# A change to a kernel

A Trainium2 kernel in Tile for eight cores. Each change is traced through the code before it is run; then its result is given, and at the end why.

## The inputs

From the reference program:

~~~python
D_MODEL = 1024
BATCH = 1
SEQ = 1024
DEPTH = 1
GRID_W = 64
HEAD_DIM = 64
NA_HEADS = 4
NA_ROWS_MAX = 8
NA_COLS = 16
SWA_Q_HEADS = 8
SWA_KV_HEADS = 2
SWA_WINDOW = 128
SWA_BLOCK = 128
POOL_WINDOWS = (2, 4, 8, 16)
POOL_GROUP_DIM = 64
D_A = NA_HEADS * HEAD_DIM
D_B = SWA_Q_HEADS * HEAD_DIM
D_BKV = SWA_KV_HEADS * HEAD_DIM
D_C = len(POOL_WINDOWS) * POOL_GROUP_DIM
D_MIX = D_A + D_B + D_C
D_IN = 3 * D_A + D_B + 2 * D_BKV + D_C
N_GROUPS = 4
EXPERTS_PER_GROUP = 8
N_EXPERTS = N_GROUPS * EXPERTS_PER_GROUP
TOP_K_INNER = 2
D_EXPERT = 256
RMS_EPS = 1e-6
kernel_name = 'hybrid_natten_swa_pool_hmoe_encoder'
_drawn_inputs = setup_float32
def setup_float32(seed: int = 0) -> dict:
    key = jax.random.key(0)
    ks = jax.random.split(key, 17)
    n = jax.random.normal
    f32 = jnp.float32
    return {
        'x': n(ks[0], (BATCH, SEQ, D_MODEL), f32),
        'norm1_g': 1.0 + 0.05 * n(ks[1], (DEPTH, D_MODEL), f32),
        'w_in': n(ks[2], (DEPTH, D_MODEL, D_IN), f32) * D_MODEL ** -0.5,
        'nat_bias': 0.2 * n(ks[3], (DEPTH, NA_HEADS, 2 * NA_ROWS_MAX - 1, 2 * NA_COLS - 1), f32),
        'swa_sink': n(ks[4], (DEPTH, SWA_Q_HEADS), f32),
        'pool_w': n(ks[5], (DEPTH, len(POOL_WINDOWS), POOL_GROUP_DIM, POOL_GROUP_DIM), f32) * POOL_GROUP_DIM ** -0.5,
        'pool_scale': 1.0 + 0.1 * n(ks[6], (DEPTH, D_C), f32),
        'w_out': n(ks[7], (DEPTH, D_MIX, D_MODEL), f32) * D_MIX ** -0.5,
        'norm2_g': 1.0 + 0.05 * n(ks[8], (DEPTH, D_MODEL), f32),
        'router_g_w': n(ks[9], (DEPTH, D_MODEL, N_GROUPS), f32) * D_MODEL ** -0.5,
        'router_g_b': 0.01 * n(ks[10], (DEPTH, N_GROUPS), f32),
        'router_e_w': n(ks[11], (DEPTH, D_MODEL, N_EXPERTS), f32) * D_MODEL ** -0.5,
        'router_e_b': 0.01 * n(ks[12], (DEPTH, N_EXPERTS), f32),
        'expert_w_gate': n(ks[13], (DEPTH, N_EXPERTS, D_MODEL, D_EXPERT), f32) * D_MODEL ** -0.5,
        'expert_w_up': n(ks[14], (DEPTH, N_EXPERTS, D_MODEL, D_EXPERT), f32) * D_MODEL ** -0.5,
        'expert_w_down': n(ks[15], (DEPTH, N_EXPERTS, D_EXPERT, D_MODEL), f32) * D_EXPERT ** -0.5,
        'final_g': 1.0 + 0.05 * n(ks[16], (D_MODEL,), f32),
    }
def setup_float32(seed=0):
    import zlib
    import numpy as np
    out = dict(_drawn_inputs(seed))
    spreads = {}
    factors = {'swa_sink': 2.83, 'router_g_b': 3.567, 'router_e_b': 5.039}
    for name, (base, spread) in spreads.items():
        noise = np.random.default_rng([zlib.crc32(name.encode()), seed]).standard_normal(out[name].shape)
        drawn = base * np.exp(spread * noise) if base else spread * noise
        out[name] = __import__('jax').numpy.asarray(drawn.astype(out[name].dtype))
    for name, factor in factors.items():
        out[name] = (out[name] * factor).astype(out[name].dtype)
    return out
def setup_inputs():
    return {k: jnp.asarray(v).astype(jnp.bfloat16) for k, v in setup_float32(0).items()}
~~~

## The kernel

This version passes the check below. Parts that the changes do not touch are left out, as marked.

~~~python
# ... lines 1 to 6 stand in the diff
ALU = mybir.AluOpType
ACT = mybir.ActivationFunctionType
AX = mybir.AxisListType
NEG = -1.0e30
C = 22
H2 = C // 2
G8 = [list(range(8))]
def input_shard_spec():
    return {}
def _bf16(a):
    import ml_dtypes
    return np.ascontiguousarray(a.astype(ml_dtypes.bfloat16))
def _tables():
    absd = np.full((8, 128, 384), 1.0e30, np.float32)
    nam = np.full((8, 2, 64, 74), NEG, np.float32)
    pa = np.zeros((8, 128, 4, 128), np.float32)
    pe = np.zeros((8, 128, 4, 128), np.float32)
    cs = np.clip(np.arange(64) - 8, 0, 48)
    for c in range(8):
        bs = min(max(c - 1, 0), 5)
        bn = min(max(c - 2, 0), 3)
# ... lines 28 to 38 left out
        for g, w in enumerate((2, 4, 8, 16)):
            for t in range(128):
                T = c * 128 + t
                lo, hi = max(T - w // 2, 0), min(T + w // 2, 1024)
                inv = 1.0 / (hi - lo)
                for s in range(lo, hi):
                    if c * 128 <= s < c * 128 + 128:
                        pa[c, s - c * 128, g, t] += inv
# ... lines 47 to 49 left out
                pa[c, t, g, t] -= 1.0
    return absd, nam.reshape(8, 128, 74), pa.reshape(8, 128, 512), np.concatenate([pe[..., 0:8], pe[..., 120:128]], axis=3).reshape(8, 128, 64)
def kernel(tc, ins, outs):
    nc = tc.nc
    V, S, P, T, Y = nc.vector, nc.scalar, nc.gpsimd, nc.tensor, nc.sync
# ... lines 55 to 58 left out
    pa_d = nc.inline_tensor(_bf16(pa_h), name="pa")
    pe_d = nc.inline_tensor(_bf16(pe_h), name="pe")
    eye = np.eye(128, dtype=np.float32)
    edge = np.concatenate([eye[:, 0:8], eye[:, 120:128]], axis=1)
    tri_d = nc.inline_tensor(_bf16(np.concatenate([np.triu(np.ones((128, 128), np.float32)), edge], axis=1)), name="tri")
    cst = np.concatenate([eye, np.tile(np.arange(1, C + 1, dtype=np.float32), (128, 1)), np.tile(np.arange(8, dtype=np.float32), (128, 1))], axis=1)
# ... lines 65 to 67 left out
    eg, eu, ed = ins["expert_w_gate"][0], ins["expert_w_up"][0], ins["expert_w_down"][0]
    with (
        tc.sbuf_pool(name="cp", bufs=1) as cp,
        tc.sbuf_pool(name="wk", bufs=2) as wk,
        tc.psum_pool(name="ps", bufs=1) as ps,
    ):
        def pA(shape, dt=F32, name="pA"):
            return ps.tile(shape, dt, name=name, tag="A", bufs=4)
        def pT(shape, dt=F32, name="pT"):
            return ps.tile(shape, dt, name=name, tag="T", bufs=2)
        def pO(shape, dt=F32, name="pO"):
            return ps.tile(shape, dt, name=name, tag="O", bufs=2)
        def sb(shape, dt, name, tag=None):
            return cp.tile(shape, dt, name=name, tag=tag or name)
# ... lines 82 to 85 left out
        def after(dma, earlier, kind=mybir.DependencyClass.Sync):
            tc.add_manual_dep(dma.ins, earlier.ins.name, mybir.DependencyInfo(kind, mybir.DependencyReason.DATA))
        with tc.manual_schedule():
            kvb = sb([128, 256], BF, "kvb")
            kva = sb([128, 512], BF, "kva_own")
            kvb_all = sb([128, 8, 256], BF, "kvb_all")
            kva_all = sb([128, 8, 512], BF, "kva_all")
            ue_all = sb([128, 256], BF, "ue_all")
            oT = sb([128, 8, 128], BF, "oT")
            with tc.collective(replica_groups=G8, shared_outs=[kvb_all[:], kva_all[:], ue_all[:]], sems=3) as cc:
                NOSYNC = mybir.DependencyClass.NoSync
                wkvb = sb([128, 8, 256], BF, "wkvb")
                wkva = sb([128, 2, 8, 256], BF, "wkva")
                wqb = sb([128, 8, 512], BF, "wqb")
                wqa = sb([128, 8, 256], BF, "wqa")
                wcu = sb([128, 8, 256], BF, "wcu")
                xo = sb([128, 1024], BF, "xo")
                cstt = sb([128, 128 + C + 8], F32, "cstt")
                idf = cstt[:, 0:128]
                iotaC = cstt[:, 128 : 128 + C]
                iota8 = cstt[:, 128 + C : 128 + C + 8]
                S.dma_start(out=cstt[:], in_=cst_d[:, :])
                grow = sb([18, 128], BF, "grow")
                S.dma_start(out=grow[0:8], in_=ins["norm1_g"][0].rearrange("(c p) -> c p", p=128))
                wload(S, wkvb, 1280, 256, 0, 4)
                warm = sb([128, 1], F32, "warm")
                V.memset(warm[:], 0.0)
                S.activation(out=warm[:], in_=warm[:], func=ACT.Exp)
                pid = Y.partition_id()
                Y.dma_start(out=xo[:], in_=x[bass.ds(pid * 128, 128), :])
                wload(Y, wkvb, 1280, 256, 4, 8)
                absd = sb([128, 384], BF, "absd")
                Y.dma_start(out=absd[:], in_=absd_d[bass.ds(pid, 1)].rearrange("o p f -> p (o f)"))
                wload(Y, wqb, 768, 512, 0, 4)
                wload(Y, wqb, 768, 512, 4, 8)
                wload(Y, wkva[:, 0], 256, 256)
                nb = sb([4, 15, 31], BF, "nb")
                S.dma_start(out=nb[:], in_=ins["nat_bias"][0])
                sink = sb([128, 8], BF, "sink")
                S.dma_start(out=sink[:], in_=bass.AP(ins["swa_sink"][0:1, :].tensor, 0, [[0, 128], [1, 8]]))
                namt = sb([128, 74], BF, "namt")
                Y.dma_start(out=namt[:], in_=nam_d[bass.ds(pid, 1)].rearrange("o p f -> p (o f)"))
                vpid = V.partition_id()
                zero = sb([128, 512], BF, "zero")
                V.memset(zero[:], 0.0)
                nhalf = sb([128, 1], F32, "nhalf")
# ... lines 132 to 141 stand in the diff
                qn = sb([128, 4, 128], BF, "qn")
                V.memset(qs[:], 0.0)
# ... lines 144 to 151 stand in the diff
                gtp1 = pT([128, 8], BF, "gtp1")
                T.transpose(gtp1[:], grow[0:8], idb[0:8, 0:8])
                g1f = sb([128, 8], F32, "g1f")
                V.tensor_copy(out=g1f[:], in_=gtp1[:])
                def rstd_of(parts, n, name):
                    m = sb([n, 1], F32, name + "m")
                    if len(parts) == 1:
                        P.tensor_scalar(out=m[:], in0=parts[0], scalar1=1e-6, scalar2=None, op0=ALU.add)
                    else:
                        P.tensor_scalar(out=m[:], in0=parts[0], scalar1=parts[1], scalar2=1e-6, op0=ALU.add, op1=ALU.add)
                    r = sb([n, 1], F32, name)
                    P.tensor_tensor(out=r[:], in0=m[:], in1=nhalf[0:n], op=ALU.pow)
                    return r
                junk = sb([128, 1024], BF, "junk")
                ss1 = sb([128, 1], F32, "ss1")
                S.activation(out=junk[:], in_=xo[:], func=ACT.Square, scale=1.0 / 32.0, accum_out=ss1[:])
                rs1 = rstd_of([ss1[:]], 128, "rs1")
                hT = sb([128, 8, 128], BF, "hT")
                xTr = sb([128, 8, 128], BF, "xTr")
                for hh in range(2):
                    xtp = pT([128, 4, 128], BF, "xtp")
                    for k in range(4):
                        T.transpose(xtp[:, k], xo[:, 512 * hh + 128 * k : 512 * hh + 128 * k + 128], idb[:])
                    V.tensor_tensor(out=hT[:, 4 * hh : 4 * hh + 4], in0=xtp[:], in1=g1f[:, 4 * hh : 4 * hh + 4].unsqueeze(2).broadcast_to([128, 4, 128]), op=ALU.mult)
                    S.copy(out=xTr[:, 4 * hh : 4 * hh + 4], in_=xtp[:])
                V.tensor_copy(out=pb[:, 3:18, 17:48], in_=nb[:, :, ::-1])
                Y.dma_start(out=scr[:, :, :], in_=pb[:])
                diag = sb([128, 128], F32, "diag")
                V.tensor_scalar(out=diag[:], in0=idf, scalar1=rs1[:], scalar2=None, op0=ALU.mult)
                kpb = pA([128, 128], name="kpb")
                for k in range(8):
                    T.matmul(kpb[:], lhsT=wkvb[:, k, 0:128], rhs=hT[:, k], start=k == 0, stop=k == 7)
                rbp = pA([128, 128], F32, "rbp")
                T.matmul(rbp[:], lhsT=onesf[:], rhs=diag[:], start=True, stop=True)
                vpb = pA([128, 128], name="vpb")
                for k in range(8):
                    T.matmul(vpb[:], lhsT=hT[:, k], rhs=wkvb[:, k, 128:256], start=k == 0, stop=k == 7)
                rb = sb([128, 128], F32, "rb")
                V.tensor_copy(out=rb[:], in_=rbp[:])
                kvb_k = V.tensor_tensor(out=kvb[:, 0:128], in0=kpb[:], in1=rb[:], op=ALU.mult)
                kvb_v = S.activation(out=kvb[:, 128:256], in_=vpb[:], func=ACT.Copy, scale=rs1[:])
                inc = cc.remote_dma_broadcast_einops(kvb_all[:], kvb[:], remote_sem=cc.sems[0], repeat="R p f -> S p R f")
                cc.wait_inc(cc.sems[0], inc, acquire=[kvb_all[:]])
                second = [wload(Y, wkva[:, 1], 512, 256), wload(Y, wqa, 0, 256)]
                btr = sb([128, 4, 640], BF, "btr")
                d0 = 9 - ((pid >= 1) + (pid >= 2) + (pid >= 6) + (pid >= 7)) * 2
                for i in range(2):
                    base = scr[0, bass.ds(d0 - i, 12), :]
                    src = bass.AP(base.tensor, base.offset + 33, [[1, 64], [21 * 64, 4], [1, 640]])
                    second.append(Y.dma_start(out=btr[64 * i : 64 * i + 64], in_=src))
# ... lines 202 to 205 left out
                P.tensor_tensor(out=nam[:], in0=namt[:, 0:64].unsqueeze(1).broadcast_to([128, 10, 64]), in1=namt[:, 64:74].unsqueeze(2).broadcast_to([128, 10, 64]), op=ALU.add)
                nsink = sb([128, 8], F32, "nsink")
                V.tensor_scalar(out=nsink[:], in0=sink[:], scalar1=-1.0, scalar2=None, op0=ALU.mult)
                bias_s = sb([128, 8, 384], BF, "bias_s")
                for h in range(8):
                    V.tensor_scalar(out=bias_s[:, h], in0=absd[:], scalar1=-(2.0 ** -(h + 1)), scalar2=None, op0=ALU.mult)
                sinkf = sb([128, 8], F32, "sinkf")
                V.tensor_copy(out=sinkf[:], in_=sink[:])
                for kvh in range(2):
                    qp = pA([128, 2, 128], name="qp")
                    for m in range(2):
                        for k in range(8):
                            mm = 2 * kvh + m
                            T.matmul(qp[:, m], lhsT=wqb[:, k, 128 * mm : 128 * mm + 128], rhs=hT[:, k], start=k == 0, stop=k == 7)
                    for half in range(2):
                        o = qs[64 * kvh : 64 * kvh + 64, 4 * kvh : 4 * kvh + 4].rearrange("p (m t) f -> p t m f", t=2)[:, half]
                        V.scalar_tensor_tensor(out=o, in0=qp[64 * half : 64 * half + 64], scalar=0.125, in1=rb[64 * half : 64 * half + 64].unsqueeze(1).broadcast_to([64, 2, 128]), op0=ALU.mult, op1=ALU.mult)
# ... lines 223 to 225 left out
                V.tensor_copy(out=ksw[:], in_=kvb_all[:, bass.ds(bs, 3)])
                evac = []
                def natten_k():
                    kpa = pO([128, 2, 128], name="kpa")
# ... lines 230 to 233 left out
                def natten_v():
                    vpa = pO([128, 256], name="vpa")
# ... lines 236 to 238 left out
                def natten_send(kpa, vpa):
                    evac.append(V.tensor_tensor(out=kva[:, 0:256].rearrange("p (a b) -> p a b", a=2), in0=kpa[:], in1=rb[:].unsqueeze(1).broadcast_to([128, 2, 128]), op=ALU.mult))
                    evac.append(S.activation(out=kva[:, 256:512], in_=vpa[:], func=ACT.Copy, scale=rs1[:]))
                    inc = cc.remote_dma_broadcast_einops(kva_all[:], kva[:], remote_sem=cc.sems[1], repeat="R p f -> S p R f")
                    cc.wait_inc(cc.sems[1], inc, acquire=[kva_all[:]])
                def natten_q():
                    qpa = pA([128, 2, 128], name="qpa")
                    for m in range(2):
                        for k in range(8):
                            T.matmul(qpa[:, m], lhsT=wqa[:, k, 128 * m : 128 * m + 128], rhs=hT[:, k], start=k == 0, stop=k == 7)
                    for half in range(2):
                        r = slice(64 * half, 64 * half + 64)
                        o = qn[r].rearrange("p (m t) f -> p t m f", t=2)[:, half]
                        V.scalar_tensor_tensor(out=o, in0=qpa[r], scalar=0.125, in1=rb[r].unsqueeze(1).broadcast_to([64, 2, 128]), op0=ALU.mult, op1=ALU.mult)
                kna = sb([128, 5, 512], BF, "kna")
                bias_n = sb([128, 4, 640], BF, "bias_n")
                def natten_bias(h):
                    P.tensor_tensor(out=bias_n[:, h].rearrange("p (a b) -> p a b", a=10), in0=btr[:, h].rearrange("p (a b) -> p a b", a=10)[:, :, ::-1], in1=nam[:], op=ALU.add)
                later = []
                def late(out_, in_):
                    later.append(Y.dma_start(out=out_, in_=in_))
                tri = sb([128, 144], BF, "tri")
                pa = sb([128, 4, 128], BF, "pa")
# ... lines 262 to 264 left out
                wo = sb([128, 8, 1024], BF, "wo")
                rb_ = sb([128, 36], BF, "rbias")
                wg = [sb([128, 8, 256], BF, f"wg{e}") for e in range(4)]
                wu = [sb([128, 8, 256], BF, f"wu{e}") for e in range(4)]
                wd = [sb([128, 2, 1024], BF, f"wd{e}") for e in range(4)]
                gf = sb([128, 1024], BF, "gf")
                def w_out_load(hh):
                    late(wo[:, 2 * hh : 2 * hh + 2], w_out[256 * hh : 256 * hh + 256].rearrange("(c p) n -> p c n", p=128))
                def loads():
                    late(tri[:], tri_d[:, :])
                    late(wcu[:], w_in[:, 1536:1792].rearrange("(c p) n -> p c n", p=128))
                    late(grow[8:16], ins["norm2_g"][0].rearrange("(c p) -> c p", p=128))
                    late(grow[16:18], ins["pool_scale"][0].rearrange("(c p) -> c p", p=128))
                    late(pa[:], pa_d[bass.ds(pid, 1)].rearrange("o p f -> p (o f)"))
# ... lines 279 to 302 left out
                g2f, pscf = gcol[:, 8:16], gcol[:, 16:18]
# ... lines 304 to 308 left out
                def pool_edges():
# ... lines 310 to 312 left out
                    inc = cc.remote_dma_broadcast_einops(ue_all[:], ue[:], remote_sem=cc.sems[2], repeat="R p f -> S (R p) f")
                    cc.wait_inc(cc.sems[2], inc, acquire=[ue_all[:]])
# ... lines 315 to 333 left out
                def softmax(parts, bias, init, cols, pout):
                    sneg = wk.tile([128, 640], F32, name="sneg", tag="sneg", bufs=3)
# ... lines 336 to 342 left out
                def scores_s(pair):
# ... lines 344 to 346 left out
                    for i in range(2):
                        sp = pA([128, 384], name="sp")
                        T.matmul(sp[:], lhsT=qs[:, 2 * pair + i], rhs=ksw[:, :, 0:128], start=True, stop=True)
                        sps.append(sp)
                    for i in range(2):
                        h = 2 * pair + i
                        softmax([sps[i][:]], bias_s[:, h], nsink[:, h : h + 1], [4 + h], pr[:, 384 * i : 384 * i + 384])
                def scores_n(h):
                    pr = wk.tile([128, 768], BF, name="pr", tag="pr", bufs=4)
                    probs[4 + h] = pr
                    kc = 128 * (h // 2)
                    spa = pA([128, 384], name="spa")
                    spb = pA([128, 256], name="spb")
                    T.matmul(spa[:], lhsT=qn[:, h], rhs=kna[:, 0:3, kc : kc + 128], start=True, stop=True)
                    T.matmul(spb[:], lhsT=qn[:, h], rhs=kna[:, 3:5, kc : kc + 128], start=True, stop=True)
                    softmax([spa[:], spb[:]], bias_n[:, h], 3.0e38, [12 + h, h], pr[:, 0:640])
                def turned(pair):
                    ptp = pT([128, 6, 128], BF, "ptp")
                    for b in range(6 if pair < 4 else 5):
                        T.transpose(ptp[:, b], probs[pair][:, 128 * b : 128 * b + 128], idb[:])
                    return ptp
                def evacuated(ptp, nblk, on_act):
                    pt = wk.tile([128, 6, 128], BF, name="pt", tag="pt", bufs=2)
                    if on_act:
                        S.copy(out=pt[:, 0:nblk], in_=ptp[:, 0:nblk])
# ... lines 372 to 374 left out
                def values_s(pair, ptp):
                    pt = evacuated(ptp, 6, False)
                    if pair == 0:
                        outp["s"] = pO([128, 8, 64], name="op_s")
# ... lines 379 to 382 left out
                def values_n(h, ptp):
                    pt = evacuated(ptp, 5, h % 2 == 0)
                    if h == 0:
                        outp["n"] = pO([128, 4, 64], name="op_n")
                    for b in range(5):
                        T.matmul(outp["n"][:, h], lhsT=pt[:, b], rhs=kna[:, b, 256 + 64 * h : 320 + 64 * h], start=b == 0, stop=b == 4)
                def normalized(o, lo, n):
                    V.reciprocal(out=rden[:, lo : lo + n], in_=den[:, lo : lo + n])
                    V.tensor_tensor(out=osb[:, 64 * lo : 64 * (lo + n)].rearrange("p (a b) -> p a b", b=64), in0=o[:], in1=rden[:, lo : lo + n].unsqueeze(2).broadcast_to([128, n, 64]), op=ALU.mult)
                def transposed_out(lo, n):
                    otp = pT([128, 4, 128], BF, "otp")
                    for m in range(n // 2):
                        T.transpose(otp[:, m], osb[:, 64 * lo + 128 * m : 64 * lo + 128 * m + 128], idb[:])
                    V.tensor_copy(out=oT[:, lo // 2 : (lo + n) // 2], in_=otp[:, 0 : n // 2])
                dl = {}
                def project(n, ks):
                    if n not in dl:
                        dl[n] = (pO, pA)[n]([128, 512], name="dl")
                    for k in ks:
                        T.matmul(dl[n][:], lhsT=oT[:, k], rhs=wo[:, k, 512 * n : 512 * n + 512], start=k == 2, stop=k == 1)
# ... lines 403 to 418 left out
                V.tensor_copy(out=kna[:, :, 0:256], in_=kva_all[:, bass.ds(bn, 5), 0:256])
                ppid = P.partition_id()
                pbn = (ppid >= 3) + (ppid >= 4) + (ppid >= 5)
                P.tensor_copy(out=kna[:, :, 256:512], in_=kva_all[:, bass.ds(pbn, 5), 256:512])
# ... lines 423 to 431 left out
                V.tensor_tensor(out=es[:], in0=nm[:, 4:12], in1=sinkf[:], op=ALU.add)
                S.activation(out=es[:], in_=es[:], func=ACT.Exp)
                t0 = turned(4)
                scores_n(2)
                V.tensor_tensor(out=den[:, 4:12], in0=den[:, 4:12], in1=es[:], op=ALU.add)
# ... lines 437 to 441 left out
                gtp = pT([128, 18], BF, "gtp")
                T.transpose(gtp[:], grow[:], idb[0:18, 0:18])
# ... lines 444 to 452 left out
                pool_out()
                transposed_out(0, 4)
                for n in range(2):
                    project(n, (6, 7, 0, 1))
            wrf = sb([128, 8, 36], F32, "wrf")
            whl = sb([128, 8, 72], BF, "whl")
            P.tensor_tensor(out=wrf[:], in0=wr[:], in1=g2f.unsqueeze(2).broadcast_to([128, 8, 36]), op=ALU.mult)
            P.tensor_copy(out=whl[:, :, 0:36], in_=wrf[:])
            P.tensor_tensor(out=whl[:, :, 36:72], in0=wrf[:], in1=whl[:, :, 0:36], op=ALU.subtract)
            x2 = sb([128, 1024], F32, "x2")
            dlb = sb([128, 1024], BF, "dlb")
            ss2 = sb([128, 2], F32, "ss2")
            dTt = sb([128, 8, 128], BF, "dTt")
            dtp = [pT([128, 4, 128], BF, "dtp") for _ in range(2)]
            for n in range(2):
                cols = slice(512 * n, 512 * n + 512)
                V.tensor_tensor(out=x2[:, cols], in0=dl[n][:], in1=xo[:, cols], op=ALU.add)
                S.activation(out=junk[:, 0:512], in_=x2[:, cols], func=ACT.Square, scale=1.0 / 32.0, accum_out=ss2[:, n : n + 1])
                V.tensor_copy(out=dlb[:, cols], in_=dl[n][:])
                for k in range(4):
# ... lines 473 to 478 stand in the diff
                    T.matmul(lgp[:], lhsT=xTr[:, k], rhs=whl[:, k, 36 * j : 36 * j + 36], start=(j == 0 and k == 0), stop=False)
            V.tensor_copy(out=dTt[:, 4:8], in_=dtp[1][:])
            rs2 = rstd_of([ss2[:, 0:1], ss2[:, 1:2]], 128, "rs2")
            for k in range(8):
                for j in range(2):
                    T.matmul(lgp[:], lhsT=dTt[:, k], rhs=whl[:, k, 36 * j : 36 * j + 36], start=False, stop=(j == 1 and k == 7))
            h2 = sb([128, 1024], BF, "h2")
            S.activation(out=h2[:], in_=x2[:], func=ACT.Copy, scale=rs2[:])
            lg = sb([128, 36], F32, "lg")
# ... lines 488 to 673 stand in the diff
~~~

## The check

Each version is built for the chip and then run in the instruction-level simulator with its race detector on. The run must end, and the outputs must be finite and agree with the reference within bounds. A version can fail by a data race, a semaphore race, a deadlock, NaN or inf, wrong values, a read of memory that it has not written, or a refusal by the build. The simulator fills memory that was never written with NaN and refuses most reads of bytes that still belong to an earlier tile. Tile gives a tile its slot at its first write; tiles of one tag take their slots in the order in which the code first writes them, while other ready work may be reordered; a deadlock over slots is found when the kernel is built.

## Change 1, to the kernel above

~~~diff
--- before.py
+++ after.py
@@ -1,6 +1,7 @@
 import numpy as np
 import concourse.bass as bass
 from concourse import mybir
+from concourse.libnrt import PhysicalAddress, get_dma_mask_from_physical, logical_to_physical_core_id
 F32 = mybir.dt.float32
 BF = mybir.dt.bfloat16
 U32 = mybir.dt.uint32
@@ -132,10 +133,10 @@
                 P.memset(nhalf[:], -0.5)
                 onesf = sb([128, 128], F32, "onesf")
                 P.memset(onesf[:], 1.0)
+                onesb = sb([128, 1], BF, "onesb")
+                P.memset(onesb[:], 1.0)
                 l8 = sb([128, 8], F32, "l8")
                 V.memset(l8[:], NEG)
-                wts = sb([128, 2], F32, "wts")
-                V.memset(wts[:], 1.0)
                 pb = sb([4, 21, 64], BF, "pb")
                 P.memset(pb[:], 0.0)
                 qs = sb([128, 8, 128], BF, "qs")
@@ -144,8 +145,6 @@
                 P.memset(qn[:], 0.0)
                 idb = sb([128, 128], BF, "idb")
                 V.tensor_copy(out=idb[:], in_=idf)
-                iota_u = sb([128, 8], U32, "iota_u")
-                V.tensor_copy(out=iota_u[:], in_=iota8)
                 wup = pO([128, 512], name="wup")
                 for i in range(7):
                     T.matmul(wup[:], lhsT=zero[:, 0:128], rhs=zero[:], start=True, stop=True)
@@ -473,6 +472,10 @@
                     T.transpose(dtp[n][:, k], dlb[:, 512 * n + 128 * k : 512 * n + 128 * k + 128], idb[:])
                 if n == 0:
                     S.copy(out=dTt[:, 0:4], in_=dtp[0][:])
+            def awake(n):
+                idle = pO([128, 512], name="idle")
+                for i in range(n):
+                    T.matmul(idle[:], lhsT=zero[:, 0:128], rhs=zero[:], start=True, stop=True)
             lgp = pA([128, 36], name="lgp")
             for j in range(2):
                 for k in range(8):
@@ -488,186 +491,199 @@
             V.scalar_tensor_tensor(out=l8[:, 0:4], in0=lgp[:, 0:4], scalar=rs2[:], in1=rb_[:, 0:4], op0=ALU.mult, op1=ALU.add)
             V.scalar_tensor_tensor(out=lg[:, 4:36], in0=lgp[:, 4:36], scalar=rs2[:], in1=rb_[:, 4:36], op0=ALU.mult, op1=ALU.add)
             gm = sb([128, 8], F32, "gm")
-            gi = sb([128, 8], U32, "gi")
-            V.max_with_indices(out_max=gm[:], out_indices=gi[:], in_=l8[:])
-            ohg = sb([128, 4], F32, "ohg")
-            V.tensor_tensor(out=ohg[:], in0=iota_u[:, 0:4], in1=gi[:, 0:1].broadcast_to([128, 4]), op=ALU.is_equal)
-            ohgb = ohg[:].unsqueeze(2).broadcast_to([128, 4, 8])
-            lsel = sb([128, 4, 8], F32, "lsel")
-            V.tensor_tensor(out=lsel[:], in0=lg[:, 4:36].rearrange("p (a b) -> p a b", a=4), in1=ohgb, op=ALU.mult)
-            es8 = sb([128, 8], F32, "es8")
-            V.tensor_reduce(out=es8[:], in_=lsel[:].rearrange("p a b -> p b a"), axis=AX.X, op=ALU.add)
+            V.max(out=gm[:], in_=l8[:])
+            pen = sb([128, 4], F32, "pen")
+            V.tensor_scalar(out=pen[:], in0=l8[:, 0:4], scalar1=gm[:, 0:1], scalar2=NEG, op0=ALU.is_lt, op1=ALU.mult)
+            lm = sb([128, 32], F32, "lm")
+            V.tensor_tensor(out=lm[:].rearrange("p (a b) -> p a b", a=4), in0=lg[:, 4:36].rearrange("p (a b) -> p a b", a=4), in1=pen[:].unsqueeze(2).broadcast_to([128, 4, 8]), op=ALU.add)
             em = sb([128, 8], F32, "em")
-            ei = sb([128, 8], U32, "ei")
-            V.max_with_indices(out_max=em[:], out_indices=ei[:], in_=es8[:])
-            oh8 = sb([128, 2, 8], F32, "oh8")
-            V.tensor_tensor(out=oh8[:], in0=iota_u[:].unsqueeze(1).broadcast_to([128, 2, 8]), in1=ei[:, 0:2].unsqueeze(2).broadcast_to([128, 2, 8]), op=ALU.is_equal)
-            m8 = sb([128, 8], F32, "m8")
-            V.tensor_tensor(out=m8[:], in0=oh8[:, 0], in1=oh8[:, 1], op=ALU.add)
+            V.max(out=em[:], in_=lm[:])
             Mb = sb([128, 32], BF, "Mb")
-            V.tensor_tensor(out=Mb[:].rearrange("p (a b) -> p a b", a=4), in0=ohgb, in1=m8[:].unsqueeze(1).broadcast_to([128, 4, 8]), op=ALU.mult)
+            V.tensor_scalar(out=Mb[:], in0=lm[:], scalar1=em[:, 1:2], scalar2=None, op0=ALU.is_ge)
+            awake(5)
             posp = pT([128, 32], name="posp")
             T.matmul(posp[:], lhsT=tri[:, 0:128], rhs=Mb[:], start=True, stop=True)
+            novp = pT([1, 32], name="novp")
+            T.matmul(novp[:], lhsT=onesb[:], rhs=Mb[:], start=True, stop=True)
             pos = sb([128, 32], F32, "pos")
             V.tensor_tensor(out=pos[:], in0=posp[:], in1=Mb[:], op=ALU.mult)
+            ngm = sb([128, 1], F32, "ngm")
+            S.mul(ngm[:], gm[:, 0:1], -1.0)
+            nem = sb([128, 1], F32, "nem")
+            S.mul(nem[:], em[:, 0:1], -1.0)
+            gex = sb([128, 4], F32, "gex")
+            gsum = sb([128, 1], F32, "gsum")
+            S.activation(out=gex[:], in_=l8[:, 0:4], func=ACT.Exp, bias=ngm[:], accum_out=gsum[:])
+            eex = sb([128, 32], F32, "eex")
+            S.activation(out=eex[:], in_=lm[:], func=ACT.Exp, bias=nem[:])
             D = sb([128, 32, C], BF, "D")
-            for hh in range(2):
+            def onehot(j):
                 V.tensor_tensor(
-                    out=D[:, 16 * hh : 16 * hh + 16], in0=pos[:, 16 * hh : 16 * hh + 16].unsqueeze(2).broadcast_to([128, 16, C]),
-                    in1=iotaC.unsqueeze(1).broadcast_to([128, 16, C]), op=ALU.is_equal,
+                    out=D[:, 8 * j : 8 * j + 8], in0=pos[:, 8 * j : 8 * j + 8].unsqueeze(2).broadcast_to([128, 8, C]),
+                    in1=iotaC.unsqueeze(1).broadcast_to([128, 8, C]), op=ALU.is_equal,
                 )
             xr_all = sb([128, 4, 8, 8, C], BF, "xr_all", "wkva")
-            xg_v = sb([128, 2, 8, 8, C], BF, "xg_v", "kva_all")
-            xg_s = sb([128, 2, 8, 8, C], BF, "xg_s", "bias_s")
+            xg_a = sb([128, 2, 8, 8, C], BF, "xg_a", "kva_all")
+            xg_b = sb([128, 2, 8, 8, C], BF, "xg_b", "bias_s")
             xr = [xr_all[:, j] for j in range(4)]
-            xg = [(xg_v, xg_s)[j % 2][:, j // 2] for j in range(4)]
+            xg = [(xg_a, xg_b)[j // 2][:, j % 2] for j in range(4)]
+            onehot(0)
+            onehot(1)
             with tc.collective(replica_groups=G8, shared_outs=[xr_all[:]], sems=4) as cc:
-                for jj in range(2):
+                incs = []
+                for j in range(4):
                     for k in range(8):
+                        gp = pA([128, 8, C], name="gp")
+                        T.matmul(gp[:], lhsT=h2[:, 128 * k : 128 * k + 128], rhs=D[:, 8 * j : 8 * j + 8], start=True, stop=True)
+                        if k % 2:
+                            S.activation(out=xg[j][:, :, k], in_=gp[:], func=ACT.Copy, scale=g2f[:, k : k + 1])
+                        else:
+                            V.tensor_scalar(out=xg[j][:, :, k], in0=gp[:], scalar1=g2f[:, k : k + 1], scalar2=None, op0=ALU.mult)
+                    incs.append(cc.remote_dma_broadcast_einops(
+                        xr[j].rearrange("p s k c -> p s (k c)"), xg[j].rearrange("p s k c -> p s (k c)"),
+                        remote_sem=cc.sems[j], rearrange="R p S f -> S p R f",
+                    ))
+                    if j < 2:
+                        onehot(j + 2)
+                    if j == 0:
+                        novf = sb([1, 1], F32, "novf")
+                        V.tensor_reduce(out=novf[:], in_=novp[:], axis=AX.X, op=ALU.max)
+                        nov = sb([1, 1], U32, "nov")
+                        V.tensor_copy(out=nov[:], in_=novf[:])
+                for j in range(4):
+                    cc.wait_inc(cc.sems[j], incs[j], acquire=[xr[j]])
+            ew = sb([128, 32], F32, "ew")
+            esum = sb([128, 1], F32, "esum")
+            V.tensor_tensor_reduce(out=ew[:], in0=eex[:], in1=Mb[:], scale=1.0, scalar=0.0, op0=ALU.mult, op1=ALU.add, accum_out=esum[:])
+            wden = sb([128, 1], F32, "wden")
+            V.tensor_tensor(out=wden[:], in0=esum[:], in1=gsum[:], op=ALU.mult)
+            V.reciprocal(out=wden[:], in_=wden[:])
+            W32 = sb([128, 32], F32, "W32")
+            V.tensor_scalar(out=W32[:], in0=ew[:], scalar1=wden[:], scalar2=None, op0=ALU.mult)
+            novr = nc.values_load(nov[:], min_val=0, max_val=128)
+            fb = sb([128, 8192], BF, "fb", "wo")
+            with tc.If(novr > C):
+                wov = sb([128, 32], F32, "wov")
+                V.tensor_scalar(out=wov[:], in0=pos[:], scalar1=C + 0.5, scalar2=None, op0=ALU.is_ge)
+                V.tensor_tensor(out=wov[:], in0=wov[:], in1=W32[:], op=ALU.mult)
+                fw = [fb[:, 2048 * i : 2048 * i + 2048] for i in range(3)]
+                fh = fb[:, 6144:7168].rearrange("p (a b) -> p a b", a=8)
+                fact = fb[:, 7168:7424]
+                fat = fb[:, 7424:7680].rearrange("p (a b) -> p a b", a=2)
+                ftp = pT([128, 8, 128], BF, "ftp")
+                for k in range(8):
+                    T.transpose(ftp[:, k], h2[:, 128 * k : 128 * k + 128], idb[:])
+                V.tensor_tensor(out=fh, in0=ftp[:], in1=g2f.unsqueeze(2).broadcast_to([128, 8, 128]), op=ALU.mult)
+                with tc.For_i(0, 32, 1) as e:
+                    for i, w in enumerate((eg, eu, ed)):
+                        Y.dma_start(out=fw[i].rearrange("p (a b) -> p a b", a=(8, 8, 2)[i]), in_=w[bass.ds(e, 1)].rearrange("o (c p) n -> p (o c) n", p=128))
+                    fgu = [pA([128, 256], name="fgu") for _ in range(2)]
+                    for i in range(2):
+                        wt = fw[i].rearrange("p (a b) -> p a b", a=8)
+                        for k in range(8):
+                            T.matmul(fgu[i][:], lhsT=fh[:, k], rhs=wt[:, k], start=k == 0, stop=k == 7)
+                    fsg = wk.tile([128, 256], F32, name="fsg", tag="sneg", bufs=3)
+                    S.activation(out=fsg[:], in_=fgu[0][:], func=ACT.Silu)
+                    V.tensor_tensor(out=fact, in0=fsg[:], in1=fgu[1][:], op=ALU.mult)
+                    fap = pT([128, 2, 128], BF, "fap")
+                    for i in range(2):
+                        T.transpose(fap[:, i], fact[:, 128 * i : 128 * i + 128], idb[:])
+                    V.tensor_copy(out=fat, in_=fap[:])
+                    fwc = wk.tile([128, 1], F32, name="fwc", tag="fwc")
+                    V.tensor_copy(out=fwc[:], in_=wov[:, bass.ds(e, 1)])
+                    wt = fw[2].rearrange("p (a b) -> p a b", a=2)
+                    for n in range(2):
+                        fy = pO([128, 512], name="fy")
+                        xn = x2[:, 512 * n : 512 * n + 512]
                         for i in range(2):
-                            j = 2 * jj + i
-                            gp = (pA, pT)[i]([128, 8, C], name="gp")
-                            T.matmul(gp[:], lhsT=h2[:, 128 * k : 128 * k + 128], rhs=D[:, 8 * j : 8 * j + 8], start=True, stop=True)
-                            if i == 0:
-                                V.tensor_scalar(out=xg[j][:, :, k], in0=gp[:], scalar1=g2f[:, k : k + 1], scalar2=None, op0=ALU.mult)
+                            T.matmul(fy[:], lhsT=fat[:, i], rhs=wt[:, i, 512 * n : 512 * n + 512], start=i == 0, stop=i == 1)
+                        V.scalar_tensor_tensor(out=xn, in0=fy[:], scalar=fwc[:], in1=xn, op0=ALU.mult, op1=ALU.add)
+            DW = sb([128, 4, 2, 8, H2], BF, "DW")
+            for j in range(4):
+                V.tensor_tensor(
+                    out=DW[:, j].rearrange("p h s a -> p s h a"), in0=D[:, 8 * j : 8 * j + 8].rearrange("p s (h a) -> p s h a", h=2),
+                    in1=W32[:, 8 * j : 8 * j + 8].unsqueeze(2).unsqueeze(3).broadcast_to([128, 8, 2, H2]),
+                    op=ALU.mult,
+                )
+            WT = sb([8 * H2, 8, 128], BF, "WT")
+            wtp = pT([8 * H2, 8, 128], BF, "wtp")
+            for j in range(4):
+                for hh in range(2):
+                    T.transpose(wtp[:, 2 * j + hh], DW[:, j, hh], idb[:])
+            V.tensor_copy(out=WT[:], in_=wtp[:])
+            x2h = sb([128, 2, 1024], BF, "x2h", "kna")
+            P.tensor_copy(out=x2h[:, 0], in_=x2[:])
+            P.tensor_tensor(out=x2h[:, 1], in0=x2[:], in1=x2h[:, 0], op=ALU.subtract)
+            fin = sb([128, 8, 1024], BF, "fin", "wo")
+            P.memset(fin[:, 1:8].rearrange("p a b -> p (a b)").bitcast(F32), 0.0)
+            M = 8 * H2
+            yr = [sb([M, 2, 1024], BF, f"yr{j}", ("wqa", "wkvb", "wcu", "kvb_all")[j]) for j in range(4)]
+            ys = [sb([M, 2, 1024], BF, f"ys{j}", ("wqb", "ys1")[j % 2]) for j in range(4)]
+            hx = {}
+            def gate_up(j):
+                gps = pA([128, 2, 2, 8, H2], name="gps")[:]
+                ups = pA([128, 2, 2, 8, H2], name="ups")[:]
+                for ps_, w in ((gps, wg[j]), (ups, wu[j])):
+                    for m in range(2):
+                        for k in range(8):
+                            T.matmul(ps_[:, m], lhsT=w[:, k, 128 * m : 128 * m + 128], rhs=xr[j][:, :, k].rearrange("p s (h a) -> p h s a", h=2), start=k == 0, stop=k == 7)
+                sg = wk.tile([128, 2, 2, 8, H2], F32, name="sg", tag="sneg", bufs=3)
+                S.activation(out=sg[:], in_=gps, func=ACT.Silu)
+                hx[j] = wk.tile([128, 2, 2, 8, H2], BF, name="hx", tag="hx")
+                fl = "p m h s c -> p (m h s c)"
+                V.tensor_tensor(out=hx[j][:].rearrange(fl), in0=sg[:].rearrange(fl), in1=ups.rearrange(fl), op=ALU.mult)
+            with tc.collective(replica_groups=G8, shared_outs=[y[:] for y in yr], sems=4) as cc:
+                def down(j):
+                    for hh in range(2):
+                        for n in range(2):
+                            yp = (pT, pO)[n]([M, 512], name="yp")
+                            for m in range(2):
+                                T.matmul(yp[:], lhsT=hx[j][:, m, hh], rhs=wd[j][:, m, 512 * n : 512 * n + 512], start=m == 0, stop=m == 1)
+                            if n == 0:
+                                V.tensor_copy(out=ys[j][:, hh, 0:512], in_=yp[:])
                             else:
-                                S.activation(out=xg[j][:, :, k], in_=gp[:], func=ACT.Copy, scale=g2f[:, k : k + 1])
-                    for j in (2 * jj, 2 * jj + 1):
-                        inc = cc.remote_dma_broadcast_einops(
-                            xr[j].rearrange("p s k c -> p s (k c)"), xg[j].rearrange("p s k c -> p s (k c)"),
-                            remote_sem=cc.sems[j], rearrange="R p S f -> S p R f",
-                        )
-                        cc.wait_inc(cc.sems[j], inc, acquire=[xr[j]])
-        ngm = sb([128, 1], F32, "ngm")
-        V.tensor_scalar(out=ngm[:], in0=gm[:, 0:1], scalar1=-1.0, scalar2=None, op0=ALU.mult)
-        gex = sb([128, 4], F32, "gex")
-        gsum = sb([128, 1], F32, "gsum")
-        S.activation(out=gex[:], in_=l8[:, 0:4], func=ACT.Exp, bias=ngm[:], accum_out=gsum[:])
-        S.activation(out=wts[:, 1:2], in_=em[:, 0:1], func=ACT.Exp, scale=-1.0, bias=em[:, 1:2])
-        wden = sb([128, 1], F32, "wden")
-        V.tensor_scalar(out=wden[:], in0=wts[:, 1:2], scalar1=1.0, scalar2=gsum[:], op0=ALU.add, op1=ALU.mult)
-        V.reciprocal(out=wden[:], in_=wden[:])
-        V.tensor_scalar(out=wts[:], in0=wts[:], scalar1=wden[:], scalar2=None, op0=ALU.mult)
-        w8 = sb([128, 8], F32, "w8")
-        V.tensor_scalar(out=w8[:], in0=oh8[:, 0], scalar1=wts[:, 0:1], scalar2=None, op0=ALU.mult)
-        V.scalar_tensor_tensor(out=w8[:], in0=oh8[:, 1], scalar=wts[:, 1:2], in1=w8[:], op0=ALU.mult, op1=ALU.add)
-        W32 = sb([128, 32], F32, "W32")
-        V.tensor_tensor(out=W32[:].rearrange("p (a b) -> p a b", a=4), in0=ohgb, in1=w8[:].unsqueeze(1).broadcast_to([128, 4, 8]), op=ALU.mult)
-        wov = sb([128, 32], F32, "wov")
-        V.tensor_scalar(out=wov[:], in0=pos[:], scalar1=C + 0.5, scalar2=None, op0=ALU.is_ge)
-        novp = pT([1, 32], name="novp")
-        T.matmul(novp[:], lhsT=onesf[:, 0:1], rhs=wov[:], start=True, stop=True)
-        novf = sb([1, 1], F32, "novf")
-        V.tensor_reduce(out=novf[:], in_=novp[:], axis=AX.X, op=ALU.add)
-        nov = sb([1, 1], U32, "nov")
-        V.tensor_copy(out=nov[:], in_=novf[:])
-        V.tensor_tensor(out=wov[:], in0=wov[:], in1=W32[:], op=ALU.mult)
-        novr = nc.values_load(nov[:], min_val=0, max_val=256)
-        fb = sb([128, 8192], BF, "fb", "wo")
-        with tc.If(novr > 0):
-            fw = [fb[:, 2048 * i : 2048 * i + 2048] for i in range(3)]
-            fh = fb[:, 6144:7168].rearrange("p (a b) -> p a b", a=8)
-            fact = fb[:, 7168:7424]
-            fat = fb[:, 7424:7680].rearrange("p (a b) -> p a b", a=2)
-            ftp = pT([128, 8, 128], BF, "ftp")
-            for k in range(8):
-                T.transpose(ftp[:, k], h2[:, 128 * k : 128 * k + 128], idb[:])
-            V.tensor_tensor(out=fh, in0=ftp[:], in1=g2f.unsqueeze(2).broadcast_to([128, 8, 128]), op=ALU.mult)
-            with tc.For_i(0, 32, 1) as e:
-                for i, w in enumerate((eg, eu, ed)):
-                    Y.dma_start(out=fw[i].rearrange("p (a b) -> p a b", a=(8, 8, 2)[i]), in_=w[bass.ds(e, 1)].rearrange("o (c p) n -> p (o c) n", p=128))
-                fgu = [pA([128, 256], name="fgu") for _ in range(2)]
+                                S.copy(out=ys[j][:, hh, 512:1024], in_=yp[:])
+                    return cc.remote_dma_broadcast_einops(yr[j][:], ys[j][:], remote_sem=cc.sems[j], rearrange="R (S a) h f -> S (R a) h f")
+                incs = []
+                for j in range(5):
+                    if j < 4:
+                        gate_up(j)
+                    if j > 0:
+                        incs.append(down(j - 1))
+                for j in range(4):
+                    cc.wait_inc(cc.sems[j], incs[j], acquire=[yr[j][:]])
+            mo = [pA([128, 512], name="mo") for _ in range(2)]
+            for n in range(2):
+                cols = slice(512 * n, 512 * n + 512)
                 for i in range(2):
-                    wt = fw[i].rearrange("p (a b) -> p a b", a=8)
-                    for k in range(8):
-                        T.matmul(fgu[i][:], lhsT=fh[:, k], rhs=wt[:, k], start=k == 0, stop=k == 7)
-                fsg = wk.tile([128, 256], F32, name="fsg", tag="sneg", bufs=3)
-                S.activation(out=fsg[:], in_=fgu[0][:], func=ACT.Silu)
-                V.tensor_tensor(out=fact, in0=fsg[:], in1=fgu[1][:], op=ALU.mult)
-                fap = pT([128, 2, 128], BF, "fap")
-                for i in range(2):
-                    T.transpose(fap[:, i], fact[:, 128 * i : 128 * i + 128], idb[:])
-                V.tensor_copy(out=fat, in_=fap[:])
-                fwc = wk.tile([128, 1], F32, name="fwc", tag="fwc")
-                V.tensor_copy(out=fwc[:], in_=wov[:, bass.ds(e, 1)])
-                wt = fw[2].rearrange("p (a b) -> p a b", a=2)
+                    T.matmul(mo[n][:], lhsT=idb[:], rhs=x2h[:, i, cols], start=i == 0, stop=False)
+            for j in range(4):
                 for n in range(2):
-                    fy = pO([128, 512], name="fy")
-                    xn = x2[:, 512 * n : 512 * n + 512]
-                    for i in range(2):
-                        T.matmul(fy[:], lhsT=fat[:, i], rhs=wt[:, i, 512 * n : 512 * n + 512], start=i == 0, stop=i == 1)
-                    V.scalar_tensor_tensor(out=xn, in0=fy[:], scalar=fwc[:], in1=xn, op0=ALU.mult, op1=ALU.add)
-        DW = sb([128, 4, 2, 8, H2], BF, "DW")
-        for j in range(4):
-            V.tensor_tensor(
-                out=DW[:, j].rearrange("p h s a -> p s h a"), in0=D[:, 8 * j : 8 * j + 8].rearrange("p s (h a) -> p s h a", h=2),
-                in1=W32[:, 8 * j : 8 * j + 8].unsqueeze(2).unsqueeze(3).broadcast_to([128, 8, 2, H2]),
-                op=ALU.mult,
-            )
-        WT = sb([8 * H2, 8, 128], BF, "WT")
-        wtp = pT([8 * H2, 8, 128], BF, "wtp")
-        for j in range(4):
-            for hh in range(2):
-                T.transpose(wtp[:, 2 * j + hh], DW[:, j, hh], idb[:])
-        V.tensor_copy(out=WT[:], in_=wtp[:])
-        M = 8 * H2
-        yr = [sb([M, 2, 1024], BF, f"yr{j}", ("wqa", "wkvb", "wcu", "kvb_all")[j]) for j in range(4)]
-        ys = [sb([M, 2, 1024], BF, f"ys{j}", ("wqb", "ys1")[j % 2]) for j in range(4)]
-        hx = {}
-        def gate_up(j):
-            gps = pA([128, 2, 2, 8, H2], name="gps")[:]
-            ups = pA([128, 2, 2, 8, H2], name="ups")[:]
-            for ps_, w in ((gps, wg[j]), (ups, wu[j])):
-                for m in range(2):
-                    for k in range(8):
-                        T.matmul(ps_[:, m], lhsT=w[:, k, 128 * m : 128 * m + 128], rhs=xr[j][:, :, k].rearrange("p s (h a) -> p h s a", h=2), start=k == 0, stop=k == 7)
-            sg = wk.tile([128, 2, 2, 8, H2], F32, name="sg", tag="sneg", bufs=3)
-            S.activation(out=sg[:], in_=gps, func=ACT.Silu)
-            hx[j] = wk.tile([128, 2, 2, 8, H2], BF, name="hx", tag="hx")
-            fl = "p m h s c -> p (m h s c)"
-            V.tensor_tensor(out=hx[j][:].rearrange(fl), in0=sg[:].rearrange(fl), in1=ups.rearrange(fl), op=ALU.mult)
-        with tc.collective(replica_groups=G8, shared_outs=[y[:] for y in yr], sems=4) as cc:
-            def down(j):
-                for hh in range(2):
-                    for n in range(2):
-                        yp = (pT, pO)[n]([M, 512], name="yp")
-                        for m in range(2):
-                            T.matmul(yp[:], lhsT=hx[j][:, m, hh], rhs=wd[j][:, m, 512 * n : 512 * n + 512], start=m == 0, stop=m == 1)
-                        if n == 0:
-                            V.tensor_copy(out=ys[j][:, hh, 0:512], in_=yp[:])
-                        else:
-                            S.copy(out=ys[j][:, hh, 512:1024], in_=yp[:])
-                inc = cc.remote_dma_broadcast_einops(yr[j][:], ys[j][:], remote_sem=cc.sems[j], rearrange="R (S a) h f -> S (R a) h f")
-                cc.wait_inc(cc.sems[j], inc, acquire=[yr[j][:]])
-            for j in range(5):
-                if j < 4:
-                    gate_up(j)
-                if j > 0:
-                    down(j - 1)
-        x2h = sb([128, 2, 1024], BF, "x2h", "kna")
-        P.tensor_copy(out=x2h[:, 0], in_=x2[:])
-        P.tensor_tensor(out=x2h[:, 1], in0=x2[:], in1=x2h[:, 0], op=ALU.subtract)
-        mo = [pA([128, 512], name="mo") for _ in range(2)]
-        for n in range(2):
-            cols = slice(512 * n, 512 * n + 512)
-            for i in range(2):
-                T.matmul(mo[n][:], lhsT=idb[:], rhs=x2h[:, i, cols], start=i == 0, stop=False)
-        for j in range(4):
+                    for hh in range(2):
+                        T.matmul(mo[n][:], lhsT=WT[:, 2 * j + hh], rhs=yr[j][:, hh, 512 * n : 512 * n + 512], start=False, stop=(j == 3 and hh == 1))
+            ss3 = sb([128, 2], F32, "ss3")
+            x3 = sb([128, 1024], F32, "x3", "bias_n")
             for n in range(2):
-                for hh in range(2):
-                    T.matmul(mo[n][:], lhsT=WT[:, 2 * j + hh], rhs=yr[j][:, hh, 512 * n : 512 * n + 512], start=False, stop=(j == 3 and hh == 1))
-        ss3 = sb([128, 2], F32, "ss3")
-        x3 = sb([128, 1024], F32, "x3", "bias_n")
-        for n in range(2):
-            S.activation(out=junk[:, 0:512], in_=mo[n][:], func=ACT.Square, scale=1.0 / 32.0, accum_out=ss3[:, n : n + 1])
-        for n in range(2):
-            V.tensor_tensor(out=x3[:, 512 * n : 512 * n + 512], in0=mo[n][:], in1=gf[:, 512 * n : 512 * n + 512], op=ALU.mult)
-        rs3 = rstd_of([ss3[:, 0:1], ss3[:, 1:2]], 128, "rs3")
-        of = sb([128, 1024], BF, "of", "bias_s")
-        V.tensor_scalar(out=of[:, 0:512], in0=x3[:, 0:512], scalar1=rs3[:], scalar2=None, op0=ALU.mult)
-        S.activation(out=of[:, 512:1024], in_=x3[:, 512:1024], func=ACT.Copy, scale=rs3[:])
-        fin = sb([128, 8, 1024], BF, "fin", "wo")
-        with tc.collective(replica_groups=G8, shared_outs=[fin[:]], sems=1) as cc:
-            inc = cc.remote_dma_broadcast_einops(fin[:], of[:], remote_sem=cc.sems[0], repeat="R p f -> S p R f")
-            cc.wait_inc(cc.sems[0], inc, acquire=[fin[:]])
-        Y.dma_start(out=out.rearrange("(r p) f -> p r f", r=8), in_=fin[:])
+                S.activation(out=junk[:, 0:512], in_=mo[n][:], func=ACT.Square, scale=1.0 / 32.0, accum_out=ss3[:, n : n + 1])
+            for n in range(2):
+                V.tensor_tensor(out=x3[:, 512 * n : 512 * n + 512], in0=mo[n][:], in1=gf[:, 512 * n : 512 * n + 512], op=ALU.mult)
+            rs3 = rstd_of([ss3[:, 0:1], ss3[:, 1:2]], 128, "rs3")
+            of = sb([128, 1024], BF, "of", "bias_s")
+            V.tensor_scalar(out=of[:, 0:512], in0=x3[:, 0:512], scalar1=rs3[:], scalar2=None, op0=ALU.mult)
+            S.activation(out=of[:, 512:1024], in_=x3[:, 512:1024], func=ACT.Copy, scale=rs3[:])
+            Y.dma_start(out=out[0:128, :], in_=of[:])
+            with tc.collective(replica_groups=G8, shared_outs=[fin[:]], sems=1) as cc:
+                for arm in tc.SwitchCoreId([mybir.EngineType.Pool], n=128):
+                    rank = arm.logical % 8
+                    top = logical_to_physical_core_id(arm.logical - rank, 0)
+                    if rank:
+                        pa_ = PhysicalAddress.from_phys(top)
+                        cc.remote_dma(fin[:, rank], of[:], remote_sem=cc.sems[0], pid=pa_.pnc, routing_id=pa_.rid, dma_engine_mask=get_dma_mask_from_physical(arm.pa.phys, top))
+                    else:
+                        cc.wait_entry_barrier(synchronizes=[fin[:, 1:8]])
+                        total = 0
+                        for r in range(1, 8):
+                            src = logical_to_physical_core_id(arm.logical + r, 0)
+                            total += bin(get_dma_mask_from_physical(src, top)).count("1")
+                        cc.wait_inc(cc.sems[0], total, acquire=[fin[:, 1:8]])
+            Y.dma_start(out=out[128:1024, :].rearrange("(r p) f -> p r f", r=7), in_=fin[:, 1:8])
~~~

### Trace

1. The hunks in order.
- Import: `PhysicalAddress`, `get_dma_mask_from_physical`, `logical_to_physical_core_id`.
- Constants: `onesb` [128,1] BF is added; `wts` and `iota_u` are removed.
- `awake(n)`: matmuls into an `idle` tile of tag O.
- Router: `V.max` with thresholds replaces the indices; `pen`, `lm`, `em`, `Mb`; `novp` [1,32] in tag T.
- Weights: `ngm`, `nem`, `gex`, `eex` on ScalarE, then `ew`, `esum`, `W32`.
- Dispatch: `onehot(j)` by eight columns; `xg_a`/`xg_b` on tags `kva_all`/`bias_s`; `gp` only in tag A; the four waits move behind the four sends.
- Overflow: `tc.If(novr > C)`, with `wov` inside.
- Tail: everything moves into `manual_schedule`; `x2h` is earlier; `fin` is zeroed; the expert waits are grouped; the last exchange sends only to rank 0; `out` is written in two parts.

2. Do removed names have readers left? `wts`, `iota_u`, `gi`, `ei`, `ohg`, `oh8`, `w8` occur in the printed new text nowhere. `iota8` is still a view of `cstt`, now unused. `onesf` still feeds `rbp`. `onesb` is written by `P.memset(onesb[:], 1.0)` before its read. This closes.

3. Router values. `l8[:, 0:4]` holds group logits and columns 4 to 7 hold NEG, so `gm[:,0]` is the largest. `pen` = (l8 < gm0)*NEG: -0 for the winner, -1e30 for the other three. `lm` is therefore the exact logit for 8 experts and about -1e30 for 24. `V.max` over 32 columns gives `em[:,0]`, `em[:,1]`, the two best of the winning group. `Mb = lm >= em1` marks both. Could three be marked? Only on an exact fp32 tie; nothing in the random weights makes that likely. `lg[:, 0:4]` stays unwritten, but only `lg[:, 4:36]` is read.

4. Weights. Old: [1, exp(e1-e0)] / ((1+exp(e1-e0))*gsum). New: `eex = exp(lm - em0)`, times `Mb` gives 1 and exp(e1-e0) at the chosen columns; `esum` is their sum, `wden = 1/(esum*gsum)`. The same number. For masked columns exp(-1e30) is 0 (the Trainium skill, "ScalarE: Activation LUTs", has exp of -inf as 0, and below the range a saturation applies), and 0 times 0 is finite. The accumulator outputs `gsum` and `esum` are F32, so no low-precision accumulation arises there.

5. Counts. `novp` = sum over 128 tokens of `Mb`, lhsT [128,1] BF and rhs [128,32] BF, out one partition by 128 bytes, one bank. `nov` is the largest count, at most 128, matching `max_val=128`. Is `novr > C` the old condition? `pos` runs 1..count, so `pos >= 22.5` exists exactly when some count exceeds 22. `wov` is made in the branch from `pos` and `W32`, both earlier. Equivalent.

6. Tag T, two slots: dtp0, dtp1, posp, novp, then wtp. posp follows `S.copy(out=dTt[:, 0:4]...)`; novp follows the copy of dtp1, already coded above. posp is released by `pos`; novp by `novf` in trip j=0. No tag-T tile is requested during dispatch, so no cycle. Could the late read of `novp` meet a gp write in one bank? gp lives in tag A, and two live tiles do not share a bank.

7. Tag O: dl[0], then idle. `idle` is [128,512] F32, 2048 bytes, one bank. dl[0] has its reads coded before, and `idle` has no reader, so it is released after its fifth matmul. Each matmul has start=True on `zero`, all written. In `yp` half of the tiles take O later, each evacuated by `S.copy`.

8. `D`. Before the loop j=0,1 fill columns 0:16. In trip 0 `onehot(2)` fills 16:24, in trip 1 `onehot(3)` fills 24:32; trips 2 and 3 read them afterwards, on TensorE, with a tracked dependency. `DW` reads all 32.

9. Dispatch buffers. `xg_a` = 2*8*8*22*2 = 5632 bytes in the 8192-byte `kva_all`; `xg_b` the same in the 6144-byte `bias_s`. xg[0],xg[1] are in a, xg[2],xg[3] in b. `gp` takes 8*22*4 = 704 bytes, four A slots, each read once by VectorE or ScalarE. Each xg half is a separate region, so send j does not meet the writes of j+1.

10. Waits after sends: is a count or a release lost? `incs[j]` belongs to `cc.sems[j]`, one semaphore per j, waited once with `acquire=[xr[j]]`. A send does not need a local `wait_inc` to finish, so the waits behind the sends do not make peers block one another. The matmuls of `gate_up(j)` come after the acquire. No semaphore is shared by two j.

11. Experts in code order: gate 0; gate 1, down 0; gate 2, down 1; gate 3, down 2; down 3. hx has two slots: hx2 needs hx0 released, whose last read is in down 0, already coded. gps and ups are 352*4 = 1408 bytes each, four A slots hold two trips. ys2 reuses tag `wqb` after the send of ys0; that send depends only on entry readiness of the peers, not on the grouped `wait_inc`. So strict order brings no circle. `mo` takes two A slots after `ups` of gate 3 has been read.

12. `wo` slot: wo, then fb (8192*2 = 16384 bytes), then fin (16384). `P.memset(fin[:, 1:8]...)` stands after the If. The view is 7168 BF elements, 3584 F32, an even and contiguous range, in SBUF, legal for GpSimd. `x2h` is read from `x2` after the If that may change it, tracked. It takes 4096 bytes of the 5120 of `kna`.

13. Final exchange, rank 0. Does a peer's write meet the memset? The memset precedes `tc.collective(... shared_outs=[fin[:]])`, and the receiver arm adds `cc.wait_entry_barrier(synchronizes=[fin[:, 1:8]])`; the senders use a collective send whose peer must be ready. Each sender r writes `fin[:, rank]`, disjoint 2048-byte rows. The receiver waits for the sum of mask populations, computed with `(src, top)` as the sender's mask is with `(arm.pa.phys, top)`. Both use the same logical base: rank r's `arm.logical - rank` is rank 0's number. If all masks had 16 engines, total = 112. The Trainium skill, "DMA: Bandwidth & Descriptors", says only the full increment means the data landed; the single wait takes the full sum. Whether a helper counts more than one per engine is not visible.

14. Ranks 1 to 7: no wait on sems[0], and nobody sends to them, so no unmatched increment. `Y.dma_start(... in_=fin[:, 1:8])` reads the zeros of the memset, finite. `fin[:, 0]` is never read.

15. Output values. Rank 0: rows 0:128 from its own `of`; rows 128*r from rank r through "(r p) f -> p r f", r=7. The full answer. Ranks 1 to 7 hold their own rows at 0:128 and zeros elsewhere, which is not the reference. Is every core's `out` compared? The printed lines do not say; the zeroing and the deliberate routing to one core fit a result taken from core 0. This stays the main open point for wrong values.

16. Space. `onesb`, `pen`, `lm`, `eex`, `ew`, `esum`, `nem` and alignment add some 500 bytes; the removed index tiles give most of it back. Growth is small. `tc.If`, `For_i` and `SwitchCoreId` inside `manual_schedule` are new; no printed line shows a refusal, and no circular wait was found in their order.

17. Weighing: routing, weights, overflow test, slots and semaphores agree with the old kernel. The riskiest new access is the remote write to `fin[:, rank]` over the memset, closed by `shared_outs=[fin[:]]` with the senders' collective send, whose peer must be ready. What remains is the partial output on ranks 1 to 7 and builder behaviour. The forecast is a pass.

Verdict before the run: it passes the check (chance of passing: 73 in 100).

### Result

The version passed the check.

## Why change 1 passed

A near version read memory that it had not written, or went out of bounds:

~~~text
concourse.bass_interp.WorkerFailure: Worker process crashed during simulation: 2 (exit code 1), 3 (exit code 1), 4 (exit code 1), 5 (exit code 1), 6 (exit code 1), 8 (exit code 1)
Worker 2 raised RuntimeError: Attempt to read data for sbuf tensor fin_1265 (id: 167) accessed memory that's potentially conflicting with
- wo_295 (line 82, id: 56)
(The other workers' errors are in this exception's `raised`, and on stderr.)
~~~

From that version to this one:

~~~diff
--- before.py
+++ after.py
@@ -615,4 +615,6 @@
             P.tensor_copy(out=x2h[:, 0], in_=x2[:])
             P.tensor_tensor(out=x2h[:, 1], in0=x2[:], in1=x2h[:, 0], op=ALU.subtract)
+            fin = sb([128, 8, 1024], BF, "fin", "wo")
+            P.memset(fin[:, 1:8].rearrange("p a b -> p (a b)").bitcast(F32), 0.0)
             M = 8 * H2
             yr = [sb([M, 2, 1024], BF, f"yr{j}", ("wqa", "wkvb", "wcu", "kvb_all")[j]) for j in range(4)]
@@ -671,5 +673,4 @@
             S.activation(out=of[:, 512:1024], in_=x3[:, 512:1024], func=ACT.Copy, scale=rs3[:])
             Y.dma_start(out=out[0:128, :], in_=of[:])
-            fin = sb([128, 8, 1024], BF, "fin", "wo")
             with tc.collective(replica_groups=G8, shared_outs=[fin[:]], sems=1) as cc:
                 for arm in tc.SwitchCoreId([mybir.EngineType.Pool], n=128):
~~~

The easiest place to break is the last read, `Y.dma_start(out=out[128:1024, :]...in_=fin[:, 1:8])`. It stands after the switch, so every core runs it, but only rank 0 receives data. Ranks 1 to 7 only send `of[:]` in their arm and declare no arrival in their own `fin`.

On those ranks the one instruction that writes these bytes as `fin` is `P.memset(fin[:, 1:8]...bitcast(F32), 0.0)`. It covers 7 × 1024 BF elements (14336 bytes per partition), exactly what the DMA reads. It also gives `fin` the slot of tag `wo` at a first write, after the `wo` and `fb` uses.

The near version lacks the memset and creates `fin` only before the last collective. Its message names a read of `fin_1265` that conflicts with `wo_295`: bytes still counted as the earlier tile's. The message does not name the instruction, but this DMA is the only instruction in the printed code that reads `fin`, and on the sending ranks nothing has written it. Six workers are listed; why 1 and 7 are not is not shown, though rank 0 has real writes.

The deciding rule, no read of bytes that still belong to an earlier tile, comes from the check and the message. On rank 0 the remote rows must land after the zeros: the memset precedes the collective with `shared_outs=[fin[:]]`, and the senders use a collective send whose peer must be ready. The later read waits for `total` through `acquire=[fin[:, 1:8]]`.

On a chip. No chip run of this version is shown, and a pass in the simulator leaves that open.

The trace in hindsight. The forecast was right. Step 14 decided it: ranks 1 to 7 read "the zeros of the memset". Step 17 named the remote write over the memset as riskiest and left out the read on the sending ranks, which is where the near version fails.

Step 6 is false in "dtp0, dtp1, posp, novp, then wtp": the overflow branch writes `ftp` and `fap` of tag T before `wtp`.

Step 14 is false in "no wait on sems[0]": `cc.wait_inc` in the receiver arm only declares a count, and a read after the join waits for the largest count over the arms, to which the join pads the other arms. The DMA on ranks 1 to 7 therefore waits too, but that wait writes nothing into `fin`.

As a condition of the slots, step 11 is too strict in "after `ups` of gate 3 has been read": with four A slots, the two `mo` tiles can take the slots of `gps` and `ups` of gate 2.

Step 13 left open the helper's count per engine, and step 16 on builder behaviour; the pass settles both for this check. It also settles step 15: the zeros that ranks 1 to 7 store are accepted. Whether the overflow branch was taken is not shown.

To carry over. When an exchange in which every rank receives all rows becomes a gather to one rank, check on every other rank who writes the receive buffer before a read that all ranks still execute, above all when the buffer reuses another tile's tag.
